# A change to a kernel

A Trainium2 kernel in raw Bass. Each change is traced through the code before it is run; then its result is given, and at the end why.

## The inputs

From the reference program:

~~~python
D_MODEL = 1024
BATCH = 1
SEQ = 2048
DEPTH = 1
CHUNK = 64
EPS = 1e-6
GDN_HEADS = 4
GDN_DK = 128
GDN_DV = 128
GDN_QK_W = GDN_HEADS * GDN_DK
GDN_V_W = GDN_HEADS * GDN_DV
CONV_WIDTH = 4
CONV_CH = 2 * GDN_QK_W + GDN_V_W
ATTN_Q_HEADS = 8
ATTN_KV_HEADS = 2
ATTN_GROUP = ATTN_Q_HEADS // ATTN_KV_HEADS
ATTN_HEAD_DIM = 64
ATTN_Q_W = ATTN_Q_HEADS * ATTN_HEAD_DIM
ATTN_KV_W = ATTN_KV_HEADS * ATTN_HEAD_DIM
WINDOW = 128
WINDOW_CHUNKS = WINDOW // CHUNK
MIX_W = GDN_V_W + ATTN_Q_W
D_FF = 4 * D_MODEL
IN_SIZES = [GDN_QK_W, GDN_QK_W, GDN_V_W, GDN_V_W, GDN_HEADS, GDN_HEADS, ATTN_Q_W, ATTN_KV_W, ATTN_KV_W]
IN_COLS = sum(IN_SIZES)
IN_SPLITS = [sum(IN_SIZES[:i + 1]) for i in range(len(IN_SIZES) - 1)]
kernel_name = 'hybrid_gdn_swa_streaming_block'
_drawn_inputs = setup_inputs
def setup_inputs(seed: int = 0) -> dict:
    key = jax.random.key(seed)
    ks = jax.random.split(key, 16)
    f32 = jnp.float32
    x = jax.random.normal(ks[0], (BATCH, SEQ, D_MODEL), f32)
    norm1_w = 1.0 + 0.02 * jax.random.normal(ks[1], (DEPTH, D_MODEL), f32)
    w_in = jax.random.normal(ks[2], (DEPTH, D_MODEL, IN_COLS), f32) * D_MODEL ** -0.5
    conv_w = jax.random.normal(ks[3], (DEPTH, CONV_WIDTH, CONV_CH), f32) * CONV_WIDTH ** -0.5
    a_log = jnp.log(jax.random.uniform(ks[4], (DEPTH, GDN_HEADS), f32, minval=1.0, maxval=16.0))
    dt = jnp.exp(jax.random.uniform(ks[5], (DEPTH, GDN_HEADS), f32,
                                    minval=float(np.log(1e-3)), maxval=float(np.log(1e-1))))
    dt_bias = dt + jnp.log(-jnp.expm1(-dt))
    gdn_norm_w = 1.0 + 0.02 * jax.random.normal(ks[6], (DEPTH, GDN_DV), f32)
    q_norm_w = 1.0 + 0.02 * jax.random.normal(ks[7], (DEPTH, ATTN_HEAD_DIM), f32)
    k_norm_w = 1.0 + 0.02 * jax.random.normal(ks[8], (DEPTH, ATTN_HEAD_DIM), f32)
    sinks = 0.5 * jax.random.normal(ks[9], (DEPTH, ATTN_Q_HEADS), f32)
    w_out = jax.random.normal(ks[10], (DEPTH, MIX_W, D_MODEL), f32) * MIX_W ** -0.5
    norm2_w = 1.0 + 0.02 * jax.random.normal(ks[11], (DEPTH, D_MODEL), f32)
    w1 = jax.random.normal(ks[12], (DEPTH, D_MODEL, D_FF), f32) * D_MODEL ** -0.5
    w2 = jax.random.normal(ks[13], (DEPTH, D_FF, D_MODEL), f32) * D_FF ** -0.5
    return {'x': x, 'norm1_w': norm1_w, 'w_in': w_in, 'conv_w': conv_w, 'a_log': a_log,
            'dt_bias': dt_bias, 'gdn_norm_w': gdn_norm_w, 'q_norm_w': q_norm_w,
            'k_norm_w': k_norm_w, 'sinks': sinks, 'w_out': w_out, 'norm2_w': norm2_w,
            'w1': w1, 'w2': w2}
def setup_inputs(seed=0):
    import zlib
    import numpy as np
    out = dict(_drawn_inputs(seed))
    spreads = {}
    factors = {'norm1_w': 3.592,
     'gdn_norm_w': 6.614,
     'q_norm_w': 8.0,
     'k_norm_w': 8.0,
     'sinks': 6.464,
     'norm2_w': 10.592}
    for name, (base, spread) in spreads.items():
        noise = np.random.default_rng([zlib.crc32(name.encode()), seed]).standard_normal(out[name].shape)
        drawn = base * np.exp(spread * noise) if base else spread * noise
        out[name] = __import__('jax').numpy.asarray(drawn.astype(out[name].dtype))
    for name, factor in factors.items():
        out[name] = (out[name] * factor).astype(out[name].dtype)
    return out
~~~

## The kernel

This version passes the check below. Parts that the changes do not touch are left out, as marked.

~~~python
import math
from contextlib import ExitStack
import numpy as np
import concourse.bass as bass
from concourse import mybir
F32 = mybir.dt.float32
F32R = mybir.dt.float32r
ALU = mybir.AluOpType
ACT = mybir.ActivationFunctionType
AX = mybir.AxisListType
P = 128
D = 1024
SEQ = 2048
TOK = 512
GROUPS = SEQ // TOK
TILES = TOK // P
KT = D // P
HEADS = 4
PAIRS = 4
HD = 64
KEYS = 192
# ... lines 22 to 28 left out
NORMS = 13
SLOTS = 4
XPARTS = 4
C_N1, C_N2, C_CONV, C_GN, C_QN, C_KN, C_ALOG, C_DT, C_SINK = 0, 8, 16, 64, 65, 66, 67, 68, 69
# ... lines 33 to 38 stand in the diff
    def after(self, g, n):
        return g * (self.per_group * self.step) + n * self.step + self.credit
def build(nc, x, w, par, con, bias, out):
    with ExitStack() as ctx:
        def sb(name, shape, dt=F32, scope=ctx):
            return scope.enter_context(nc.sbuf_tensor(name, shape, dt))
        def signal(name, per_group, credit=0, step=1):
            return Signal(ctx.enter_context(nc.semaphore(name)), per_group, credit, step)
        stage = sb("stage", [P, SLOTS, KT, P])
        w_h = sb("w_h", [P, 2, KT, P], F32R)
        w_l = sb("w_l", [P, 2, KT, P], F32R)
        xs = sb("xs", [P, KT, TOK])
        h_h = sb("h_h", [P, KT, TOK], F32R)
        with ExitStack() as s:
            x_next = sb("x_next", [P, KT, TOK], F32, s)
        h_l = sb("h_l", [P, KT, TOK], F32R)
# ... lines 55 to 61 stand in the diff
        bia = sb("bia", [P, 2, PAIRS, 2, KEYS])
        prm = sb("prm", [P, N_PAR])
        nalog = sb("nalog", [P, 1])
        nsink = sb("nsink", [P, 2 * PAIRS])
        eps = sb("eps", [P, 1])
        att = sb("att", [P, 2, 12])
        sm = sb("sm", [P, TILES, 28])
        with ExitStack() as s:
            ff_h = sb("ff_h", [P, 16, TOK], F32R, s)
            ff_l = sb("ff_l", [P, 16, TOK], F32R, s)
        qkvz = sb("qkvz", [P, 16, TOK])
# ... lines 73 to 82 stand in the diff
        dt_ = sb("dt", [P, 2, HEADS, P])
        at_ = sb("at", [P, 2, HEADS, P])
        xi = sb("xi", [P, 2, HEADS, P])
        ti = sb("ti", [P, 2, HEADS, P])
        kb = sb("kb", [P, 2, HEADS, P])
        qk = sb("qk", [P, 2, HEADS, P])
        with ExitStack() as s:
# ... lines 90 to 92 left out
            ht = sb("ht", [P, 2, TOK], F32, s)
            fb = sb("fb", [P, 2, TOK], F32, s)
            ff = sb("ff", [P, 2, TOK], F32, s)
        ss = sb("ss", [P, 2, 2, KEYS])
# ... lines 97 to 103 stand in the diff
            return ps[:, b, :].rearrange("p (h c) -> p h c", h=HEADS)
        I = cst[:, K_ID, :]
        R64, A4 = slice(0, 64), slice(32, 36)
        X, E, U, L = (rw[R64, i] for i in range(4))
        def wide(v):
# ... lines 109 to 114 stand in the diff
            return m.rearrange("p h c -> p (h c)")
        def per_head(m):
            return m.unsqueeze(1).to_broadcast([P, HEADS, P])
# ... lines 118 to 137 left out
        copied = signal("copied", 6)
        nsq_ready = signal("nsq_ready", NORMS)
        nsum_done = signal("nsum_done", NORMS)
        nln_done = signal("nln_done", NORMS)
        nrr_ready = signal("nrr_ready", NORMS)
        normed = signal("normed", NORMS + 1)
        row_act = signal("row_act", 5)
        row_dve = signal("row_dve", 8 + TILES)
        vt_sum = signal("vt_sum", 1)
        vt_ready = signal("vt_ready", 2)
        B = {n: signal(n, TILES) for n in
             ("p_gr p_br p_gg p_kt p_vt p_kq p_t0 p_wt p_vv p_oo p_su p_on "
              "dta_r d2 db_r at_r x0a x0 qk_r vb_r kb_r kd_r o1 o2 mlo "
              "eg_r dt_r t0 wtc vnc osq_r oln orr mhi qd_r").split()}
        B2 = {n: signal(n, 2) for n in ("c2",)}
        B1 = {n: signal(n, 1) for n in "p_rowt tok ng c1 egt".split()}
# ... lines 154 to 159 left out
        s_ready = signal("s_ready", TILES * HEADS)
        A = {n: signal(n, TILES * PAIRS) for n in
             "p_sc p_pt ss_r amax nmax sdiff den_r rden p_ready es_r ptc".split()}
        p_ov = signal("p_ov", TILES)
        ahi = signal("ahi", TILES)
        alo = signal("alo", TILES)
# ... lines 166 to 186 left out
        def _(pool):
            def load_next(g):
                for i in range(XPARTS):
                    part = slice(i * (KT // XPARTS), (i + 1) * (KT // XPARTS))
# ... lines 191 to 198 left out
                    pool.wait_ge(B["eg_r"].sem, B["eg_r"].after(g, t + 1))
# ... lines 200 to 213 left out
        def _(act):
# ... lines 215 to 228 left out
            def n1_square(g, k):
                part = next_loaded[k // (KT // XPARTS)]
# ... lines 231 to 247 left out
            with act.Fori(0, GROUPS) as g:
# ... lines 249 to 252 left out
                def conv_input(i, s):
# ... lines 254 to 256 left out
                    act.copy(raw[:, s % 2, 0:3], tail[:, i * 4 + s, :]).then_inc(raw_ready.sem, 1)
                    act.wait_ge(raw_ready.sem, raw_ready.after(g, (i * 4 + s) * 3 + 2))
                    act.nop(nofuse=True)
                    act.copy(tail[:, i * 4 + s, :], ps[:, A0 + s % 2, TOK - 3:]).then_inc(raw_ready.sem, 1)
# ... lines 261 to 268 left out
                for m in range(GATE):
# ... lines 270 to 272 left out
                    act.wait_ge(unit_done.sem, unit_done.after(g, CONV + m + 1))
                    act.activation(qkvz[:, 12 + m, :], ps[:, A0 + m % 2, :], ACT.Silu).then_inc(z_ready.sem, 1)
                act.preload_act_table_set("natural_log_exp_and_others")
                def norm_root(n):
                    act.wait_ge(nsum_done.sem, nsum_done.after(g, n + 1))
# ... lines 278 to 283 stand in the diff
                act.copy(rw[0:32, 1], ps[0:32, A0, :]).then_inc(row_act.sem, 1)
                norm_root(0)
                split_hi(g, U_BA, 2)
                act.wait_ge(unit_done.sem, unit_done.after(g, U_AV + 1))
                act.copy(avr[:], ps[:, A0 + 1, :]).then_inc(copied.sem, 1)
                act.wait_ge(row_dve.sem, row_dve.after(g, 1))
                act.wait_ge(row_act.sem, row_act.after(g, 2))
                act.activation(E, E, ACT.Exp, scale=-1.0).then_inc(row_act.sem, 1)
# ... lines 292 to 295 left out
                act.copy(akr[:], ps[:, A0, :]).then_inc(copied.sem, 1)
                act.wait_ge(row_dve.sem, row_dve.after(g, 2))
                act.activation(L, U, ACT.Ln).then_inc(row_act.sem, 1)
                norm_root(3)
                norm_root(4)
                act.copy(vt[:, 0], vt[:, TILES]).then_inc(vt_ready.sem, 1)
                act.wait_ge(vt_ready.sem, vt_ready.after(g, 1))
                act.wait_ge(vt_sum.sem, vt_sum.after(g, 1))
                act.copy(vt[:, 1:], heads(OV)).then_inc(vt_ready.sem, 1)
                for j in range(PAIRS):
                    split_hi(g, U_BA, 4 + j)
                    act.wait_ge(unit_done.sem, unit_done.after(g, U_AQ + j + 1))
                    act.copy(aq[:, j], ps[:, A0 + (U_AQ + j) % 2, :]).then_inc(copied.sem, 1)
                    if j == 0:
                        act.wait_ge(row_dve.sem, row_dve.after(g, 3))
# ... lines 311 to 316 stand in the diff
                    b = n % 2
                    act.wait_ge(A["nmax"].sem, A["nmax"].after(g, n + 1))
                    if n == 0:
                        act.wait_ge(pads.sem, pads.after(g, 1))
                    for e in range(2):
                        act.activation(pp[:, b, e, HD:], ss[:, b, e], ACT.Exp, bias=att[:, b, NMAX][:, e:e + 1],
                                       accum_out=att[:, b, SUM][:, e:e + 1])
                    act.wait_ge(A["sdiff"].sem, A["sdiff"].after(g, n + 1))
                    act.activation(att[:, b, SEXP], att[:, b, SDIF], ACT.Exp).then_inc(A["es_r"].sem, 1)
# ... lines 326 to 374 stand in the diff
                    def out_square(a):
                        w(B["p_oo"], a)
                        act.activation(at_[:, a], heads(ring(a, 0)), ACT.Square).then_inc(B["osq_r"].sem, 1)
                    def out_root(a):
                        w(B["p_on"], a)
                        act.activation(dt_[:, a], heads(PT), ACT.Ln, bias=eps[:, 0:1]).then_inc(B["oln"].sem, 1)
                        w(B["oln"], a)
                        act.activation(dt_[:, a], dt_[:, a], ACT.Exp, scale=-0.5).then_inc(B["orr"].sem, 1)
                    def mix_hi(a):
                        t = 2 * q + a
# ... lines 385 to 390 stand in the diff
                    out_square(1)
                    mix_hi(0)
# ... lines 393 to 402 left out
                for k in range(KT):
                    act.activation(h_h[:, k], xs[:, k], ACT.Copy, scale=prm[:, C_N2 + k:C_N2 + k + 1]).then_inc(N2["hh_ready"].sem, 1)
# ... lines 405 to 435 left out
        def _(dve):
            def own(sig, g, n):
                dve.wait_ge(sig.sem, sig.after(g, n))
# ... lines 439 to 481 left out
            with dve.Fori(0, GROUPS) as g:
# ... lines 483 to 553 left out
                for j in range(PAIRS):
                    split_lo(g, U_BA, 4 + j)
                    norm_apply(5 + 2 * j)
                    norm_square(7 + 2 * j) if 7 + 2 * j < NORMS else None
                    norm_apply(6 + 2 * j) if j < 3 else None
# ... lines 559 to 566 stand in the diff
                    dve.wait_ge(A["p_sc"].sem, A["p_sc"].after(g, n + 1))
# ... lines 568 to 574 stand in the diff
                    own(A["amax"], g, n + 1)
                    sink = nsink[:, 2 * j:2 * j + 2]
                    dve.scalar_tensor_tensor(out=att[:, b, NMAX], in0=att[:, b, MAX], scalar=-1.0,
                                             in1=sink, op0=ALU.mult, op1=ALU.min).then_inc(A["nmax"].sem, 1)
                    own(A["nmax"], g, n + 1)
                    dve.tensor_tensor(att[:, b, SDIF], att[:, b, NMAX], sink, ALU.subtract).then_inc(A["sdiff"].sem, 1)
                def softmax(n):
                    b = n % 2
                    dve.wait_ge(A["es_r"].sem, A["es_r"].after(g, n + 1))
                    dve.tensor_tensor(att[:, b, RDEN], att[:, b, SUM], att[:, b, SEXP], ALU.add).then_inc(A["den_r"].sem, 1)
                    own(A["den_r"], g, n + 1)
                    dve.reciprocal(att[:, b, RDEN], att[:, b, RDEN]).then_inc(A["rden"].sem, 1)
                    own(A["rden"], g, n + 1)
# ... lines 588 to 628 stand in the diff
                        dve.tensor_tensor(d1[:, a], heads(ring(a, 1)), dt_[:, a], ALU.mult).then_inc(B["db_r"].sem, 1)
                        w(B["db_r"], a)
                        w(B["p_gg"], a)
                        dve.tensor_tensor(at_[:, a], heads(ring(a, 0)), d1[:, a], ALU.mult).then_inc(B["at_r"].sem, 1)
                        w(B["at_r"], a)
# ... lines 634 to 655 stand in the diff
                            dve.wait_ge(p_y.sem, p_y.after(g, n + 1))
                            dve.tensor_tensor(flat(d1[:, a])[:, 0:256].rearrange("p (h c) -> p h c", h=HEADS),
# ... lines 658 to 681 stand in the diff
                        dve.wait_ge(s_ready.sem, s_ready.after(g, (t + 1) * HEADS))
                        dve.scalar_tensor_tensor(out=eg[:, a], in0=heads(ring(a, 0)), scalar=prm[:, C_GN:C_GN + 1],
                                                 in1=dt_[:, a], op0=ALU.mult, op1=ALU.mult).then_inc(B["o1"].sem, 1)
                        w(B["o1"], a)
                        dve.tensor_tensor(eg[:, a], eg[:, a], qkvz[:, 12:16, t * P:t * P + P], ALU.mult).then_inc(B["o2"].sem, 1)
                    def mix_lo(a):
                        t = 2 * q + a
                        tile = slice(t * P, t * P + P)
# ... lines 690 to 695 stand in the diff
                    mix_lo(0)
                    gated(1)
                    mix_lo(1)
                dve.wait_ge(x_loaded.sem, x_loaded.after(g, 1))
                for m in range(KT):
                    split_lo(g, U_OUT, m + 1)
                    dve.wait_ge(unit_done.sem, unit_done.after(g, U_OUT + m + 1))
                    dve.tensor_tensor(xs[:, m], ps[:, m % 2, :], xs[:, m], ALU.add).then_inc(res.sem, 1)
                    if m:
                        acc_add(N2, g, m - 1)
                for k in range(KT):
                    dve.wait_ge(N2["hh_ready"].sem, N2["hh_ready"].after(g, k + 1))
                    dve.scalar_tensor_tensor(out=h_l[:, k], in0=xs[:, k], scalar=prm[:, C_N2 + k:C_N2 + k + 1],
                                             in1=h_h[:, k].bitcast(F32), op0=ALU.mult,
                                             op1=ALU.subtract).then_inc(N2["h_ready"].sem, 1)
# ... lines 711 to 759 left out
        def _(pe):
            def mm(o, a, b, start=True, stop=True):
                return pe.matmul(o, a, b, start=start, stop=stop)
            def unit(g, u, n, bank, rhs, start=True, stop=True, first=None, order=range(KT)):
# ... lines 764 to 767 left out
                for k in order:
# ... lines 769 to 772 left out
                    last = mm(o, w_l[:, b, k], r_h(k), False, stop and k == order[-1])
# ... lines 774 to 778 left out
            def mean(N, g):
                pe.wait_ge(N["acc_ready"].sem, N["acc_ready"].after(g, KT))
                mm(ps[:, OV, :], cst[:, K_MEANX, :], acc[:]).then_inc(N["mean_done"].sem, 1)
            mean(N1, 0)
            with pe.Fori(0, GROUPS) as g:
# ... lines 784 to 789 left out
                for m in range(GATE):
                    if m < 2:
                        pe.wait_ge(raw_ready.sem, raw_ready.after(g, (CONV + m) * 3 - 3))
                    else:
                        pe.wait_ge(z_ready.sem, z_ready.after(g, m - 1))
                    unit(g, CONV, m, A0 + m % 2, hid)
                def norm_sum(n):
                    pe.wait_ge(nsq_ready.sem, nsq_ready.after(g, n + 1))
                    mm(ps[:, NS + n % 2, :], cst[:, K_ONE if n < 8 else K_HALF, :], nq[:, n % 2]).then_inc(nsum_done.sem, 1)
                pe.wait_ge(z_ready.sem, z_ready.after(g, 3))
                unit(g, U_BA, 0, A0, hid)
                norm_sum(0)
                pe.wait_ge(z_ready.sem, z_ready.after(g, 4))
                unit(g, U_BA, 1, A0 + 1, hid)
# ... lines 804 to 806 left out
                unit(g, U_BA, 2, A0, hid)
                norm_sum(3)
                norm_sum(4)
                pe.wait_ge(copied.sem, copied.after(g, 1))
# ... lines 811 to 828 stand in the diff
                    o = ps[:, PT, :].rearrange("p (e c k) -> p e c k", e=2, c=2)
                    for e in range(2):
                        for c in range(2):
                            last = pe.transpose(o[:, e, c], pp[:, n % 2, e, c * P:c * P + P], I)
                    last.then_inc(A["p_pt"].sem, 1)
                def ov(n):
                    t, j = n // PAIRS, n % PAIRS
                    pe.wait_ge(A["ptc"].sem, A["ptc"].after(g, n + 1))
                    if n == 0:
                        pe.wait_ge(vt_ready.sem, vt_ready.after(g, 2))
                    if t and j == 0:
                        pe.wait_ge(alo.sem, alo.after(g, t))
                    for e in range(2):
                        r = slice(HD * e, HD * e + HD)
                        for c in range(2):
# ... lines 844 to 898 stand in the diff
                            if l == 0:
                                w(B["t0"], a)
# ... lines 901 to 903 left out
                            o = ps[:, ring(a, 3 * l + (l == 0)), 0:256].rearrange("p (h n b) -> p h n b", h=HEADS, b=2 << l)
                            four(o, lambda o, h: mm(o, at_[:, a, h], first_half(ti[:, a, h], l)), p_y)
# ... lines 906 to 923 stand in the diff
                    def values(a):
                        w(B["wtc"], a)
                        if 2 * q + a:
                            pe.wait_ge(s_ready.sem, s_ready.after(g, (2 * q + a) * HEADS))
# ... lines 928 to 956 stand in the diff
                        pe.wait_ge(alo.sem, alo.after(g, TILES))
                    if k == 0:
                        pe.wait_ge(B["mlo"].sem, B["mlo"].after(g, TILES))
# ... lines 960 to 1081 left out
def kernel(x, norm1_w, w_in, conv_w, a_log, dt_bias, gdn_norm_w, q_norm_w, k_norm_w, sinks, w_out, norm2_w, w1, w2):
# ... lines 1083 to 1087 left out
    con, bias = constants()
# ... lines 1089 to 1101 left out
~~~

## The check

Each version is built for the chip and then run in the instruction-level simulator with its race detector on. The run must end, and the outputs must be finite and agree with the reference within bounds. A version can fail by a data race, a semaphore race, a deadlock, NaN or inf, wrong values, a read of memory that it has not written, or a refusal by the build. The simulator fills memory that was never written with NaN and refuses most reads of bytes that still belong to an earlier tile. The race detector takes semaphore waits and drains, with what follows from them, as order. Queue order serves between TensorE's matmuls and transposes, except in the row-tile case below; on another engine it does not order a compute instruction's write after an earlier compute instruction's read, whatever the distance. It also counts as data races, when nothing orders them, two engines on one PSUM bank and 32-partition quadrant, reads included; two matmuls from different row tiles of one tiling mode into one bank and quadrant; and two Pool instructions in which different Q7 cores both read or both write the same 16 partitions, the cores being counted from each operand's start partition. A wait on an engine's compute instruction covers its earlier compute instructions. Most reads of SBUF or PSUM bytes last written under another tensor's name are refused, padding included.

## Change 1, to the kernel above

~~~diff
--- before.py
+++ after.py
@@ -33,6 +33,14 @@
 N_PAR = C_SINK + 2 * PAIRS
 K_ID, K_ONE, K_MEAN, K_MEANX, K_HALF, K_CAUS, K_M0, K_LEV, K_SEL = 0, 1, 2, 3, 4, 5, 6, 7, 10
 N_CONST = K_SEL + 2 * HEADS
+STEPS = (
+    {"decay": (0,), "gram": (1,), "level0": (2,), "level1": (3,), "level2": (4,), "level3": (5,),
+     "level4": (6,), "level5": (7,), "w": (8,), "value": (9,)},
+    {"before": (10,), "decay": (11,), "gram": (12,), "level1": (13,), "level2": (14,), "level3": (15,),
+     "level4": (16,), "level5": (17,), "w": (18,)},
+)
+def ends_tile(k):
+    return k // PAIRS - 1 if k >= PAIRS and k % PAIRS == 2 else None
 class Signal:
     def __init__(self, sem, per_group, credit=0, step=1):
         self.sem, self.per_group, self.credit, self.step = sem, per_group, credit, step
@@ -55,7 +63,7 @@
         aq = sb("aq", [P, PAIRS, TOK])
         kn = sb("kn", [P, HD + TOK])
         vt = sb("vt", [P, 1 + TILES, P])
-        state = sb("state", [P, HEADS, P])
+        state = sb("state", [P, 2, HEADS, P])
         tail = sb("tail", [P, CONV, 3])
         row = sb("row", [64, TOK])
         cst = sb("cst", [P, N_CONST, P])
@@ -73,10 +81,10 @@
         with ExitStack() as s:
             raw = sb("raw", [P, 2, 3 + TOK], F32, s)
             cy = sb("cy", [P, 2, TOK], F32, s)
+            akr = sb("akr", [P, TOK], F32, s)
+            avr = sb("avr", [P, TOK], F32, s)
             nq = sb("nq", [P, 2, TOK], F32, s)
             rr = sb("rr", [P, 2, TOK], F32, s)
-            akr = sb("akr", [P, TOK], F32, s)
-            avr = sb("avr", [P, TOK], F32, s)
             rw = sb("rw", [P, 4, TOK], F32, s)
         eg = sb("eg", [P, 2, HEADS, P])
         d1 = sb("d1", [P, 2, HEADS, P])
@@ -97,7 +105,7 @@
         pp = sb("pp", [P, 2, 2, 256])
         pts = sb("pts", [P, 2, 2, 2, P])
         ps = ctx.enter_context(nc.psum_tensor("ps", [P, 8, 512], F32))
-        SC0, PT, OV, NS, A0 = 0, 2, 3, 4, 6
+        SC, PT, OV, NS, A0 = 0, 2, 3, 1, 6
         def ring(a, k):
             return 4 + 2 * a + k % 2
         def heads(b):
@@ -109,6 +117,10 @@
             return v.unsqueeze(2).to_broadcast([P, HEADS, P])
         BETA, GC, NGC, DGC, EGC, CB, CD = (slice(4 * i, 4 * i + 4) for i in range(7))
         MAX, NMAX, SUM, SDIF, SEXP, RDEN = (slice(2 * i, 2 * i + 2) for i in range(6))
+        def rows_bank():
+            return ps[:, SC:SC + 2, 2 * P:].rearrange("p b (h c) -> p b h c", h=2)
+        def two_by_two(m):
+            return m.rearrange("p (b h) c -> p b h c", b=2)
         def first_half(m, l):
             return m.rearrange("p (n two b) -> p n two b", two=2, b=2 << l)[:, :, 0, :]
         def flat(m):
@@ -278,6 +290,15 @@
                     act.activation(rr[:, n % 2], ps[:, NS + n % 2, :], ACT.Ln, bias=eps[:, 0:1]).then_inc(nln_done.sem, 1)
                     act.wait_ge(nln_done.sem, nln_done.after(g, n + 1))
                     act.activation(rr[:, n % 2], rr[:, n % 2], ACT.Exp, scale=-0.5).then_inc(nrr_ready.sem, 1)
+                def wt(s, t):
+                    act.wait_ge(s.sem, s.after(g, t + 1))
+                def decay(t):
+                    a = t % 2
+                    wt(B["d2"], t)
+                    act.activation(eg[:, a], heads(ring(a, 0)), ACT.Exp).then_inc(B["eg_r"].sem, 1)
+                    for h in range(HEADS):
+                        e = act.activation(dt_[:, a, h], d1[:, a, h], ACT.Exp, bias=sm[:, t, NGC][:, h:h + 1])
+                    e.then_inc(B["dt_r"].sem, 1)
                 split_hi(g, U_BA, 1)
                 act.wait_ge(unit_done.sem, unit_done.after(g, U_BA + 1))
                 act.activation(X, ps[R64, A0, :], ACT.Identity, bias=prm[R64, C_DT:C_DT + 1]).then_inc(row_act.sem, 1)
@@ -311,6 +332,11 @@
                         act.wait_ge(row_act.sem, row_act.after(g, 4))
                         act.activation(U, L, ACT.Exp, scale=-1.0).then_inc(row_act.sem, 1)
                     norm_root(5 + 2 * j)
+                    if j == PAIRS - 1:
+                        act.wait_ge(B1["tok"].sem, B1["tok"].after(g, 1))
+                        act.activation(sm[:, :, EGC], sm[:, :, GC], ACT.Exp).then_inc(B1["egt"].sem, 1)
+                        act.wait_ge(B1["ng"].sem, B1["ng"].after(g, 1))
+                        decay(0)
                     norm_root(6 + 2 * j)
                 split_hi(g, U_BA, 8)
                 def exps(n):
@@ -326,49 +352,41 @@
                 def pt_copy(n):
                     act.wait_ge(A["p_pt"].sem, A["p_pt"].after(g, n + 1))
                     act.copy(pts[:, n % 2], ps[:, PT, :].rearrange("p (e c k) -> p e c k", e=2, c=2)).then_inc(A["ptc"].sem, 1)
+                def att_out(t):
+                    act.wait_ge(p_ov.sem, p_ov.after(g, t + 1))
+                    act.copy(h_h[:, 4:8, t * P:t * P + P], heads(OV)).then_inc(ahi.sem, 1)
                 for q in range(TILES // 2):
-                    def tick(k):
-                        if 0 <= k - 2 < 2 * PAIRS:
-                            pt_copy(q * 2 * PAIRS + k - 2)
-                        if k < 2 * PAIRS:
-                            exps(q * 2 * PAIRS + k)
-                    def att_out(a):
-                        t = 2 * q + a
-                        act.wait_ge(p_ov.sem, p_ov.after(g, t + 1))
-                        act.copy(h_h[:, 4:8, t * P:t * P + P], heads(OV)).then_inc(ahi.sem, 1)
+                    def attend(stage):
+                        for k in STEPS[q].get(stage, ()):
+                            if 0 <= k - 2 < TILES * PAIRS:
+                                pt_copy(k - 2)
+                            if k < TILES * PAIRS:
+                                exps(k)
+                            if ends_tile(k) is not None:
+                                att_out(ends_tile(k))
                     def w(s, a):
-                        act.wait_ge(s.sem, s.after(g, 2 * q + a + 1))
-                    if q == 0:
-                        act.wait_ge(B1["tok"].sem, B1["tok"].after(g, 1))
-                        act.activation(sm[:, :, EGC], sm[:, :, GC], ACT.Exp).then_inc(B1["egt"].sem, 1)
-                        act.wait_ge(B1["ng"].sem, B1["ng"].after(g, 1))
-                    for a in range(2):
-                        w(B["d2"], a)
-                        act.activation(eg[:, a], heads(ring(a, 0)), ACT.Exp).then_inc(B["eg_r"].sem, 1)
-                        for h in range(HEADS):
-                            e = act.activation(dt_[:, a, h], d1[:, a, h], ACT.Exp, bias=sm[:, 2 * q + a, NGC][:, h:h + 1])
-                        e.then_inc(B["dt_r"].sem, 1)
-                    tick(0)
+                        wt(s, 2 * q + a)
+                    attend("before")
+                    for a in range(1 if q == 0 else 0, 2):
+                        decay(2 * q + a)
+                    attend("decay")
                     pair = slice(2 * q, 2 * q + 2)
                     act.activation(sm[:, pair, CD], sm[:, pair, DGC], ACT.Exp).then_inc(B2["c2"].sem, 1)
+                    attend("gram")
                     for a in range(2):
                         w(B["p_t0"], a)
                         act.copy(ti[:, a], heads(ring(a, 0))).then_inc(B["t0"].sem, 1)
-                    tick(1)
                     for l in range(LEVELS + 1):
                         for a in range(2):
                             if l:
                                 n = q * 2 * LEVELS + 2 * (l - 1) + a
                                 act.wait_ge(p_x.sem, p_x.after(g, n + 1))
                                 act.copy(xi[:, a], heads(ring(a, 3 * l + 1))).then_inc(x_ready.sem, 1)
-                        for k in (2 + 2 * l, 3 + 2 * l):
-                            if k <= 10:
-                                tick(k)
-                            if k in (6, 10):
-                                att_out(k // 10)
+                        attend(f"level{l}")
                     for a in range(2):
                         w(B["p_wt"], a)
                         act.copy(ti[:, a], heads(ring(a, 0))).then_inc(B["wtc"].sem, 1)
+                    attend("w")
                     def v_new(a):
                         w(B["p_vv"], a)
                         act.copy(d1[:, a], heads(ring(a, 1))).then_inc(B["vnc"].sem, 1)
@@ -385,6 +403,7 @@
                         w(B["o2"], a)
                         act.copy(h_h[:, 0:4, t * P:t * P + P], eg[:, a]).then_inc(B["mhi"].sem, 1)
                     v_new(0)
+                    attend("value")
                     out_square(0)
                     v_new(1)
                     out_root(0)
@@ -559,8 +578,28 @@
                     norm_square(8 + 2 * j) if 8 + 2 * j < NORMS else None
                     if j == 1:
                         rows_end()
+                dve.wait_ge(B1["p_rowt"].sem, B1["p_rowt"].after(g, 1))
+                dve.tensor_copy(sm[:, :, 0:8].rearrange("p t (c h) -> p t c h", c=2),
+                                ps[:, OV, 0:256].rearrange("p (t c h) -> p t c h", t=TILES, c=2)[:, :, :, 0:4]
+                                ).then_inc(B1["tok"].sem, 1)
+                own(B1["tok"], g, 1)
+                dve.tensor_scalar(sm[:, :, NGC], sm[:, :, GC], -1.0, None, ALU.mult).then_inc(B1["ng"].sem, 1)
+                def wt(s, t):
+                    dve.wait_ge(s.sem, s.after(g, t + 1))
+                def decay(t):
+                    a = t % 2
+                    wt(B["p_gr"], t)
+                    dve.tensor_tensor(d1[:, a], heads(ring(a, 0)), per_head(cst[:, K_CAUS, :]),
+                                      ALU.add).then_inc(B["dta_r"].sem, 1)
+                    dve.tensor_tensor(sm[:, t, DGC].unsqueeze(2), heads(ring(a, 0))[:, :, P - 1:P],
+                                      sm[:, t, GC].unsqueeze(2), ALU.subtract).then_inc(B["d2"].sem, 1)
+                decay(0)
+                decay(1)
                 norm_apply(12)
                 dve.memset(pp[:, :, :, 0:HD], 0.0).then_inc(pads.sem, 1)
+                own(B1["egt"], g, 1)
+                dve.scalar_tensor_tensor(out=sm[:, :, CB], in0=sm[:, :, EGC], scalar=-1.0, in1=sm[:, :, BETA],
+                                         op0=ALU.mult, op1=ALU.mult).then_inc(B1["c1"].sem, 1)
                 split_lo(g, U_BA, 8)
                 def scores(n):
                     b, j = n % 2, n % PAIRS
@@ -568,7 +607,7 @@
                     var = (g + 3) // 4 if n < PAIRS else 1
                     if n == 0:
                         dve.wait_ge(bias_loaded, 16)
-                    dve.scalar_tensor_tensor(out=ss[:, b], in0=ps[:, SC0:SC0 + 2, 0:KEYS], scalar=HD ** -0.5,
+                    dve.scalar_tensor_tensor(out=ss[:, b], in0=ps[:, SC:SC + 2, 0:KEYS], scalar=HD ** -0.5,
                                              in1=bia[:, var, j], op0=ALU.mult, op1=ALU.add).then_inc(A["ss_r"].sem, 1)
                     own(A["ss_r"], g, n + 1)
                     dve.tensor_reduce(att[:, b, MAX], ss[:, b], AX.X, ALU.max).then_inc(A["amax"].sem, 1)
@@ -588,41 +627,28 @@
                     dve.tensor_tensor(pp[:, b, :, HD:], pp[:, b, :, HD:],
                                       att[:, b, RDEN].unsqueeze(2).to_broadcast([P, 2, KEYS]),
                                       ALU.mult).then_inc(A["p_ready"].sem, 1)
+                def att_out(t):
+                    tile = slice(t * P, t * P + P)
+                    dve.wait_ge(ahi.sem, ahi.after(g, t + 1))
+                    dve.tensor_tensor(h_l[:, 4:8, tile], heads(OV), h_h[:, 4:8, tile].bitcast(F32),
+                                      ALU.subtract).then_inc(alo.sem, 1)
                 for q in range(TILES // 2):
-                    def tick(k):
-                        if k < 2 * PAIRS:
-                            scores(q * 2 * PAIRS + k)
-                        if 0 <= k - 1 < 2 * PAIRS:
-                            softmax(q * 2 * PAIRS + k - 1)
-                    def att_out(a):
-                        t = 2 * q + a
-                        tile = slice(t * P, t * P + P)
-                        dve.wait_ge(ahi.sem, ahi.after(g, t + 1))
-                        dve.tensor_tensor(h_l[:, 4:8, tile], heads(OV), h_h[:, 4:8, tile].bitcast(F32),
-                                          ALU.subtract).then_inc(alo.sem, 1)
+                    def attend(stage):
+                        for k in STEPS[q].get(stage, ()):
+                            if k < TILES * PAIRS:
+                                scores(k)
+                            if 0 <= k - 1 < TILES * PAIRS:
+                                softmax(k - 1)
+                            if ends_tile(k) is not None:
+                                att_out(ends_tile(k))
                     def w(s, a):
-                        dve.wait_ge(s.sem, s.after(g, 2 * q + a + 1))
+                        wt(s, 2 * q + a)
                     def w2(s):
                         dve.wait_ge(s.sem, s.after(g, q + 1))
-                    if q == 0:
-                        dve.wait_ge(B1["p_rowt"].sem, B1["p_rowt"].after(g, 1))
-                        dve.tensor_copy(sm[:, :, 0:8].rearrange("p t (c h) -> p t c h", c=2),
-                                        ps[:, PT, 0:256].rearrange("p (t c h) -> p t c h", t=TILES, c=2)[:, :, :, 0:4]
-                                        ).then_inc(B1["tok"].sem, 1)
-                        own(B1["tok"], g, 1)
-                        dve.tensor_scalar(sm[:, :, NGC], sm[:, :, GC], -1.0, None, ALU.mult).then_inc(B1["ng"].sem, 1)
-                    for a in range(2):
-                        w(B["p_gr"], a)
-                        dve.tensor_tensor(d1[:, a], heads(ring(a, 0)), per_head(cst[:, K_CAUS, :]),
-                                          ALU.add).then_inc(B["dta_r"].sem, 1)
-                        t = 2 * q + a
-                        dve.tensor_tensor(sm[:, t, DGC].unsqueeze(2), heads(ring(a, 0))[:, :, P - 1:P],
-                                          sm[:, t, GC].unsqueeze(2), ALU.subtract).then_inc(B["d2"].sem, 1)
-                    tick(0)
-                    if q == 0:
-                        own(B1["egt"], g, 1)
-                        dve.scalar_tensor_tensor(out=sm[:, :, CB], in0=sm[:, :, EGC], scalar=-1.0, in1=sm[:, :, BETA],
-                                                 op0=ALU.mult, op1=ALU.mult).then_inc(B1["c1"].sem, 1)
+                    attend("before")
+                    for a in range(2 if q else 0):
+                        decay(2 * q + a)
+                    attend("decay")
                     for a in range(2):
                         w(B["p_br"], a)
                         w(B["dt_r"], a)
@@ -634,22 +660,23 @@
                         dve.tensor_tensor(xi[:, a], at_[:, a], per_head(cst[:, K_M0, :]), ALU.mult).then_inc(B["x0a"].sem, 1)
                         w(B["x0a"], a)
                         dve.tensor_tensor(xi[:, a], xi[:, a], per_head(I), ALU.add).then_inc(B["x0"].sem, 1)
+                    attend("gram")
                     for a in range(2):
                         w(B["p_kq"], a)
                         dve.tensor_tensor(qk[:, a], heads(ring(a, 1)), dt_[:, a], ALU.mult).then_inc(B["qk_r"].sem, 1)
-                    def key_value(a):
+                    def value_rows(a):
                         t = 2 * q + a
-                        tile = slice(t * P, t * P + P)
                         w(B["p_vt"], a)
-                        dve.tensor_tensor(qkvz[:, 8:12, tile], heads(OV), wide(sm[:, t, BETA]), ALU.mult).then_inc(B["vb_r"].sem, 1)
+                        dve.tensor_tensor(two_by_two(qkvz[:, 8:12, t * P:t * P + P]), rows_bank(), two_by_two(wide(sm[:, t, BETA])),
+                                          ALU.mult).then_inc(B["vb_r"].sem, 1)
+                    def key_rows(a):
+                        t = 2 * q + a
                         w(B["p_kt"], a)
                         own(B1["c1"], g, 1)
-                        dve.tensor_tensor(kb[:, a], heads(PT), wide(sm[:, t, CB]), ALU.mult).then_inc(B["kb_r"].sem, 1)
+                        dve.tensor_tensor(two_by_two(kb[:, a]), rows_bank(), two_by_two(wide(sm[:, t, CB])), ALU.mult).then_inc(B["kb_r"].sem, 1)
                         w2(B2["c2"])
-                        dve.tensor_tensor(qkvz[:, 4:8, tile], heads(PT), wide(sm[:, t, CD]), ALU.mult).then_inc(B["kd_r"].sem, 1)
-                    key_value(0)
-                    tick(1)
-                    key_value(1)
+                        dve.tensor_tensor(two_by_two(qkvz[:, 4:8, t * P:t * P + P]), rows_bank(), two_by_two(wide(sm[:, t, CD])),
+                                          ALU.mult).then_inc(B["kd_r"].sem, 1)
                     for l in range(LEVELS):
                         for a in range(2):
                             n = q * 2 * LEVELS + 2 * l + a
@@ -658,24 +685,22 @@
                                               ps[:, ring(a, 3 * l + (l == 0)), 0:256].rearrange("p (h c) -> p h c", h=HEADS),
                                               cst_lev(cst, l).unsqueeze(1).to_broadcast([P, HEADS, 64]),
                                               ALU.mult).then_inc(y_ready.sem, 1)
-                        if 2 + 2 * l <= 10:
-                            tick(2 + 2 * l)
-                        if l in (2, 4):
-                            att_out(l // 4)
+                        if l < 4:
+                            (value_rows, key_rows)[l % 2](l // 2)
                         for a in range(2):
                             n = q * 2 * LEVELS + 2 * l + a
                             dve.wait_ge(p_u.sem, p_u.after(g, n + 1))
                             tc = first_half(flat(ti[:, a]), l)
                             dve.tensor_tensor(tc, ps[:, ring(a, 3 * l + 2), 0:256].rearrange("p (n b) -> p n b", b=2 << l),
                                               tc, ALU.add).then_inc(t_ready.sem, 1)
-                        if 3 + 2 * l <= 9:
-                            tick(3 + 2 * l)
+                        attend(f"level{l}")
+                    attend("w")
                     def new_state(a):
                         w(B["p_su"], a)
                         for h in range(HEADS):
-                            dve.scalar_tensor_tensor(out=state[:, h], in0=state[:, h], scalar=eg[:, a, h, P - 1:P],
-                                                     in1=heads(ring(a, 1))[:, h], op0=ALU.mult,
-                                                     op1=ALU.add).then_inc(s_ready.sem, 1)
+                            dve.scalar_tensor_tensor(out=state[:, (a + 1) % 2, h], in0=state[:, a, h],
+                                                     scalar=eg[:, a, h, P - 1:P], in1=heads(ring(a, 1))[:, h],
+                                                     op0=ALU.mult, op1=ALU.add).then_inc(s_ready.sem, 1)
                     def gated(a):
                         t = 2 * q + a
                         w(B["orr"], a)
@@ -690,6 +715,7 @@
                         w(B["mhi"], a)
                         dve.tensor_tensor(h_l[:, 0:4, tile], eg[:, a], h_h[:, 0:4, tile].bitcast(F32),
                                           ALU.subtract).then_inc(B["mlo"].sem, 1)
+                    attend("value")
                     new_state(0)
                     gated(0)
                     new_state(1)
@@ -811,18 +837,40 @@
                 for t in range(TILES):
                     last = pe.transpose(heads(OV)[:, t], avr[:, t * P:t * P + P], I)
                 last.then_inc(vt_sum.sem, 1)
+                def wt(s, t):
+                    pe.wait_ge(s.sem, s.after(g, t + 1))
+                def four(o, f, sig):
+                    for h in range(HEADS):
+                        last = f(o[:, h], h)
+                    last.then_inc(sig.sem, 1)
+                def decay(t):
+                    a, tile = t % 2, row[0:64, t * P:t * P + P]
+                    four(heads(ring(a, 0)), lambda o, h: mm(o, cst[0:64, K_SEL + 4 + h, :], tile), B["p_gr"])
+                    four(heads(ring(a, 1)), lambda o, h: mm(o, cst[0:64, K_SEL + h, :], tile), B["p_br"])
                 for j in range(PAIRS):
                     pe.wait_ge(copied.sem, copied.after(g, j + 1))
                     unit(g, U_BA, 3 + j, A0 + (U_AQ + j) % 2, hid)
                     norm_sum(5 + 2 * j)
+                    if j == PAIRS - 1:
+                        pe.wait_ge(row_dve.sem, row_dve.after(g, row_dve.per_group))
+                        pe.nop(nofuse=True)
+                        for t in range(TILES):
+                            last = pe.transpose(ps[:, OV, 64 * t:64 * t + 64], row[0:64, t * P:(t + 1) * P],
+                                                cst[0:64, K_ID, 0:64])
+                        last.then_inc(B1["p_rowt"].sem, 1)
+                        decay(0)
+                        pe.wait_ge(copied.sem, copied.after(g, 6))
+                        decay(1)
                     norm_sum(6 + 2 * j)
                 def sc(n):
                     t, j = n // PAIRS, n % PAIRS
                     if n:
                         pe.wait_ge(A["ss_r"].sem, A["ss_r"].after(g, n))
+                    if n < PAIRS:
+                        pe.wait_ge(normed.sem, normed.after(g, 11 + n))
                     for e in range(2):
                         r = slice(HD * e, HD * e + HD)
-                        last = mm(ps[:, SC0 + e, 0:KEYS], aq[r, j, t * P:t * P + P], kn[r, t * P:t * P + KEYS])
+                        last = mm(ps[:, SC + e, 0:KEYS], aq[r, j, t * P:t * P + P], kn[r, t * P:t * P + KEYS])
                     last.then_inc(A["p_sc"].sem, 1)
                 def pt(n):
                     pe.wait_ge(A["p_ready"].sem, A["p_ready"].after(g, n + 1))
@@ -844,55 +892,47 @@
                             last = mm(heads(OV)[r, j], vt[:, t + c, r], pts[:, n % 2, e, c], c == 0, c == 1)
                     if j == PAIRS - 1:
                         last.then_inc(p_ov.sem, 1)
-                pe.wait_ge(normed.sem, normed.after(g, NORMS + 1))
-                pe.wait_ge(row_dve.sem, row_dve.after(g, row_dve.per_group))
                 for q in range(TILES // 2):
-                    def tick(k):
-                        if k < 2 * PAIRS:
-                            sc(q * 2 * PAIRS + k)
-                        if 0 <= k - 3 < 2 * PAIRS:
-                            ov(q * 2 * PAIRS + k - 3)
-                        if 0 <= k - 2 < 2 * PAIRS:
-                            pt(q * 2 * PAIRS + k - 2)
+                    def attend(stage):
+                        for k in STEPS[q].get(stage, ()):
+                            if k < TILES * PAIRS:
+                                sc(k)
+                            if 0 <= k - 3 < TILES * PAIRS:
+                                ov(k - 3)
+                            if stage == "before":
+                                w(B["oln"], -1)
+                            if 0 <= k - 2 < TILES * PAIRS:
+                                pt(k - 2)
                     def w(s, a):
-                        pe.wait_ge(s.sem, s.after(g, 2 * q + a + 1))
-                    def four(o, f, sig):
-                        for h in range(HEADS):
-                            last = f(o[:, h], h)
-                        last.then_inc(sig.sem, 1)
+                        wt(s, 2 * q + a)
                     def part(i, a):
                         return qkvz[:, 4 * i:4 * i + 4, (2 * q + a) * P:(2 * q + a + 1) * P]
-                    tick(0)
-                    if q == 0:
-                        for t in range(TILES):
-                            last = pe.transpose(ps[:, PT, 64 * t:64 * t + 64], row[0:64, t * P:(t + 1) * P],
-                                                cst[0:64, K_ID, 0:64])
-                        last.then_inc(B1["p_rowt"].sem, 1)
-                    for a in range(2):
-                        if q:
-                            w(B["o1"], a - 2)
-                        four(heads(ring(a, 0)), lambda o, h: mm(o, cst[0:64, K_SEL + 4 + h, :], row[0:64, (2 * q + a) * P:(2 * q + a + 1) * P]), B["p_gr"])
-                        four(heads(ring(a, 1)), lambda o, h: mm(o, cst[0:64, K_SEL + h, :], row[0:64, (2 * q + a) * P:(2 * q + a + 1) * P]), B["p_br"])
-                    def transposes(a):
-                        four(heads(PT), lambda o, h: pe.transpose(o, part(1, a)[:, h], I), B["p_kt"])
-                        four(heads(OV), lambda o, h: pe.transpose(o, part(2, a)[:, h], I), B["p_vt"])
+                    attend("before")
+                    for a in range(2 if q else 0):
+                        w(B["o1"], a - 2)
+                        decay(2 * q + a)
+                    attend("decay")
                     for a in range(2):
                         w(B["eg_r"], a)
                         four(heads(ring(a, 0)), lambda o, h: mm(o, part(1, a)[:, h], part(1, a)[:, h]), B["p_gg"])
-                    if q == 0:
-                        pe.wait_ge(B1["tok"].sem, B1["tok"].after(g, 1))
-                    else:
-                        w(B["oln"], -1)
-                    transposes(0)
+                    attend("gram")
                     for a in range(2):
                         w(B["db_r"], a)
                         four(heads(ring(a, 1)), lambda o, h: mm(o, part(1, a)[:, h], part(0, a)[:, h]), B["p_kq"])
                     for a in range(2):
                         w(B["x0"], a)
                         four(heads(ring(a, 0)), lambda o, h: pe.transpose(o, xi[:, a, h], I), B["p_t0"])
-                    tick(1)
-                    w(B["kd_r"], 0)
-                    transposes(1)
+                    def token_rows(l):
+                        a, i, sig = l // 2, (2, 1)[l % 2], (B["p_vt"], B["p_kt"])[l % 2]
+                        if l:
+                            w(B["kd_r"], a - 1) if l % 2 == 0 else w(B["vb_r"], a)
+                        n = STEPS[q][f"level{l - 1}" if f"level{l - 1}" in STEPS[q] else "gram"][0] + 1
+                        pe.wait_ge(A["ss_r"].sem, A["ss_r"].after(g, n))
+                        for h in range(HEADS):
+                            last = pe.transpose(rows_bank()[:, h // 2, h % 2], part(i, a)[:, h], I)
+                        last.then_inc(sig.sem, 1)
+                    def rows_out(l):
+                        w((B["vb_r"], B["kd_r"])[l % 2], l // 2)
                     for l in range(LEVELS + 1):
                         n = q * 2 * LEVELS + 2 * l
                         for a in range(2 if l < LEVELS else 0):
@@ -906,18 +946,17 @@
                         for a in range(2 if l else 0):
                             pe.wait_ge(t_ready.sem, t_ready.after(g, n - 2 + a + 1))
                             four(heads(ring(a, 3 * l + 1)), lambda o, h: pe.transpose(o, ti[:, a, h], I), p_x)
-                        if l == 0:
-                            w(B["kd_r"], 1)
-                        if 2 + 2 * l <= 10:
-                            tick(2 + 2 * l)
+                        if l < 4:
+                            token_rows(l)
                         for a in range(2 if l < LEVELS else 0):
                             if l:
                                 pe.wait_ge(x_ready.sem, x_ready.after(g, n - 2 + a + 1))
                             pe.wait_ge(y_ready.sem, y_ready.after(g, n + a + 1))
                             o = ps[:, ring(a, 3 * l + 2), 0:256].rearrange("p (h c) -> p h c", h=HEADS)
                             four(o, lambda o, h: mm(o, xi[:, a, h], flat(d1[:, a])[:, 64 * h:64 * h + 64]), p_u)
-                        if 3 + 2 * l <= 9:
-                            tick(3 + 2 * l)
+                        if l < 4:
+                            rows_out(l)
+                        attend(f"level{l}")
                     for a in range(2):
                         pe.wait_ge(x_ready.sem, x_ready.after(g, (q + 1) * 2 * LEVELS - 1 + a))
                         four(heads(ring(a, 0)), lambda o, h: mm(o, kb[:, a, h], xi[:, a, h]), B["p_wt"])
@@ -928,29 +967,33 @@
                         o = heads(ring(a, 1))
                         for h in range(HEADS):
                             mm(o[:, h], xi[:, a, h], part(2, a)[:, h], True, False)
-                            last = mm(o[:, h], ti[:, a, h], state[:, h], False, True)
+                            last = mm(o[:, h], ti[:, a, h], state[:, a, h], False, True)
                         last.then_inc(B["p_vv"].sem, 1)
                     def state_and_out(a):
                         w(B["vnc"], a)
+                        four(heads(ring(a, 1)), lambda o, h: mm(o, part(1, a)[:, h], d1[:, a, h]), B["p_su"])
                         w(B["qd_r"], a)
                         o = heads(ring(a, 0))
                         for h in range(HEADS):
-                            mm(o[:, h], state[:, h], part(0, a)[:, h], True, False)
+                            mm(o[:, h], state[:, a, h], part(0, a)[:, h], True, False)
                             last = mm(o[:, h], d1[:, a, h], qk[:, a, h], False, True)
                         last.then_inc(B["p_oo"].sem, 1)
-                        four(heads(ring(a, 1)), lambda o, h: mm(o, part(1, a)[:, h], d1[:, a, h]), B["p_su"])
                     def out_mean(a):
                         w(B["osq_r"], a)
                         if a:
                             w(B["oln"], 0)
+                        elif q == 0:
+                            pe.wait_ge(A["ptc"].sem, A["ptc"].after(g, STEPS[q]["value"][0] - 1))
                         mm(ps[:, PT, :], cst[:, K_MEAN, :], flat(at_[:, a])).then_inc(B["p_on"].sem, 1)
+                    attend("w")
                     values(0)
+                    attend("value")
                     state_and_out(0)
                     values(1)
                     out_mean(0)
                     state_and_out(1)
                     out_mean(1)
-                last = pe.transpose(ps[:, SC0, 0:P], I, I)
+                last = pe.transpose(ps[:, SC, 0:P], I, I)
                 last.then_inc(unit_done.sem, 1)
                 def mix_ready(k):
                     if k == HEADS:
~~~

### Trace

1. Hunks in order.
   - `STEPS` and `ends_tile` spread attention steps 0..18 over the stages of both pairs.
   - `state` gains a factor of 2.
   - `akr`/`avr` move ahead of `nq`.
   - `SC, PT, OV, NS, A0 = 0, 2, 3, 1, 6`: the norm sums move from banks 4,5 to 1,2.
   - `rows_bank` names columns 256..511 of banks 0 and 1.
   - ACT: `decay(0)` runs inside the norm loop; `attend` replaces `tick`; `EGC` is formed earlier.
   - DVE: `tok`, `ng`, both decays and `c1` move forward; the row products read `rows_bank`; `new_state` alternates copies.
   - PE: the row transposes go to OV; decays 0 and 1 run before `norm_sum(12)`; the two waits before the q loop are removed; `sc` gains a `normed` wait; `token_rows` is new; `p_su` is issued before `p_oo`.

2. The reordered overlay. In words per partition: raw 0..1029, cy to about 2055, akr to about 2567, avr to about 3079, then nq and rr. `eg` covers 0..1023, `d1` 1024..2047, `dt_` 2048..3071, `at_` 3072..4095. Does the early decay overwrite live input? `eg` and `d1` fall on raw and cy, used by the convolution, which is finished before the attention units. `dt_[:, 0]` falls on cy's end and akr. ACT writes it after `d2`, a DVE increment that comes after the DVE uses of akr. nq and rr, still needed by norm 12, begin beyond `dt_`. `at_` is written by DVE only after `norm_apply(12)`. This overlay closes.

3. The row transposes into OV, bank 3. The previous reader is `act.copy(vt[:, 1:], heads(OV))`. At j=3 PE has passed `copied` 4. ACT increments `copied` for avr, akr, aq0, aq1, and the vt copy stands before aq0. That wait covers the read. `row_dve` at its full count covers the writes of `row`.

4. The decay banks. `decay(0)` uses 4 and 5, which no longer hold norm sums. `decay(1)` uses 6 and 7, the A0 pair, after `pe.wait_ge(copied.sem, copied.after(g, 6))`. The sixth copy is the last aq, so ACT has emptied the A0 banks. Progress: DVE reaches `decay(0)` after `norm_apply(11)`, ACT after `norm_root(11)`, and PE issues it after `norm_sum(11)`. None of the three needs norm 12 yet, so there is no cycle.

5. Norm sums in the new banks. `norm_sum(n)` writes bank 1 + n%2. Norm 0 goes to 1, norm 5 to 2, norm 11 to 2 and norm 12 to 1. For reuse within the loop, norm 12 follows norm 10 in bank 1. Its `nsq_ready` count of 13 comes from DVE at j=2, behind `norm_apply(10)`, which in turn needs ACT's root. That reuse closes.

6. Who uses bank 1 after norm 12? ACT reads it in `act.activation(rr[:, n % 2], ps[:, NS + n % 2, :], ACT.Ln, ...)` with n=12. The next PE write is `sc(0)`, stage "decay" of q=0. Its e=1 matmul writes `ps[:, SC + e, 0:KEYS]`, which is bank 1, columns 0..191, on all 128 output partitions. The Ln reads all 512 columns of the same bank.

7. What orders the two? PE's sequence is `norm_sum(12)`, then q=0: `attend("before")` is empty, `range(2 if q else 0)` is empty, and `attend("decay")` calls `sc(0)`. In it `if n:` is false, so there is no `ss_r` wait. The only wait is `normed.after(g, 11 + n)`, which for g=0, n=0 is 11. The signal has 14 increments per group. `norm_apply(12)` is the last apply on DVE. Thirteen norms and one extra increment put 11 at about norm 9, consistent with aq0 being the ninth index. The body of `norm_apply` is left out, but for the wait to help, a count of 11 would have to follow norm 12's root, and the 14 per group over applies 0..12 do not fit that.

8. Could an earlier PE wait cover the Ln? `copied` 6 is incremented before `norm_root(11)`. `nsq_ready` 13 comes from DVE at j=2. `row_dve` is complete before p_rowt. The Ln itself waits on `nsum_done` 13, incremented by `norm_sum(12)`, so it must come after every PE wait just listed. No semaphore leads from the Ln to PE before `sc(0)`. The removed `normed.after(g, NORMS + 1)` did carry that order: 14 requires `norm_apply(12)`, hence `nrr_ready`, hence the Ln. In the old layout the norm banks were 4 and 5 as well.

9. Is the overlap also real in time? ACT performs `EGC`, one `eg` exponential and four `dt_` exponentials before `norm_root(12)`. PE has `normed` 11 already or nearly, and issues `sc(0)` straight behind `norm_sum(12)`. The write can therefore replace 192 columns of the norm sum before the Ln reads them. At best the two engines meet in one bank × quadrant, which the Trainium skill's PSUM page calls a collision whatever the columns. Queue order on PE says nothing about ACT's read.

10. `sc(1)`..`sc(3)` wait for `ss_r` and `normed` 12..14. Waiting 14 at n=3 comes too late for `sc(0)`. Norm 11 in bank 2 meets no early writer: `pt(0)` needs `p_ready`, produced by DVE after `norm_apply(12)`.

11. The row halves of banks 0 and 1. `token_rows(0)` in q=0 takes `STEPS[0]["gram"][0] + 1` = 2 and waits for two `ss_r`, so scores 0 and 1 have been read. `rows_out(0)` waits for `vb_r` before the next `sc`. At l=3, `kd_r` for a=1 is waited for before step 5's scores. DVE does both the score and the row reads, so no second reading engine enters this alternation. This alternation closes.

12. State copies: tile a reads `state[:, a]` and writes copy `(a + 1) % 2`, so tile 1 returns to copy 0 for the next pair. `values(1)` waits for `s_ready`. `p_su` in ring(a,1) follows `vnc`, which has copied d1 out of that bank. No fault appears there.

13. Weighing: the finding is the unordered pair in bank 1, the ACT Ln of norm 12 against PE's `sc(0)`. It occurs in the first group, before any output, and the missing order holds on every schedule. Altered values could follow, but the detector should report the access first. The forecast is a data race.

Verdict before the run: it fails with a data race (chance of passing: 4 in 100).

### Result

The version failed with a data race.

~~~text
PsumBankConflict: PSUM bank conflict (core 0): Activation READ(ps) and the earlier PE WRITE(ps) both use PSUM bank 1, partitions 0-31, and nothing orders them: the earlier instruction is PE instruction #592 and engine Activation is only synchronized with PE instructions through #590.
Prior Instruction I-4238 :  PE Matmult out=[dt.float32@ps_set+512:[[4096, 128], [1, 192]]] in=[dt.float32@kn_set+36864:[[576, 64], [1, 192]], dt.float32@aq_set+131072:[[2048, 64], [1, 128]]] start_tensor_calc=True stop_tensor_calc=True tile_size=(64, 128) tile_position=(64, 0)  update:S[p_sc]++1
Current Instruction I-821 : ACT Activation wait:S[nsum_done]>=R[Activation_tmp_818] out=[dt.float32@rr_set:[[1024, 128], [1, 512]]] in=[dt.float32@ps_set+512:[[4096, 128], [1, 512]], dt.float32@eps_set:[[1, 128], [1, 1]], 1, 0] func=ActivationFunctionType.Ln  update:S[nln_done]++1
~~~

## Trying a fix

Steps 6 to 8 found this fault. In the message, Activation I-821 is norm 12's Ln, the READ of bank 1; PE #592, I-4238, is `sc(0)`'s e=1 matmul, offset 512, updating `p_sc`. The repair tried here makes `sc(0)` wait for that Ln.

~~~diff
--- before.py
+++ after.py
@@ -869,4 +869,6 @@
                     if n < PAIRS:
                         pe.wait_ge(normed.sem, normed.after(g, 11 + n))
+                    if n == 0:
+                        pe.wait_ge(nln_done.sem, nln_done.after(g, NORMS))
                     for e in range(2):
                         r = slice(HD * e, HD * e + HD)
~~~

The Ln of norm 12 itself raises `nln_done` to its thirteenth count, so `sc(0)` follows the read. `norm_sum(12)` and both decays are already issued, so ACT can reach it without a cycle. The next group's increments follow later PE sums, so the count is safe. The main risk is a second fault among the moved banks and overlays, with left-out lines unseen; the printed ones seem to close. Chance of passing: 82 in 100.

The patched version passed the check.

The pass confirms that waiting for `nln_done` 13 orders norm 12's Ln before `sc(0)` and brings no cycle or second fault in the check; the patched version was not run on a chip. The patch cures the fault by real order. It gives up the overlap of `sc(0)` with that Ln, including the e=0 matmul into bank 0, which had no need of the wait. The early decays and the narrowed `normed` waits remain.

## Why change 1 failed

The deciding rule is that two engines may not use one PSUM bank and quadrant without order, reads included. It stands in the check's description and in the Trainium skill's PSUM page, which reports error 1004 and wrong read data on trn2. Before the change, `normed.after(g, NORMS + 1)` covered every root, and the norm sums shared no bank with a score. On a chip, wrong results or error 1004 are possible; this version was not run on one.

The trace in hindsight. Right cause. Steps 6 to 8 decided it and hold. Step 7 inferred from a count, with the body of `norm_apply` left out, that 11 does not cover norm 12; the message settles that by calling the PE write the earlier instruction. Step 2 leaned on unseen DVE uses of akr, and step 9's timing was a guess when written. The patched version keeps the overlay, the early decays, the shared row halves and the two state copies, and the check found no fault in these parts, which steps 2, 4, 11 and 12 examine. The trace named no second fault, and the patched run showed none.

To carry over. When a broad wait is narrowed or PSUM banks are reassigned, take each engine's last access, read or write, of a bank's old use and find what orders it before another engine's first access of the new use in the same quadrant. Check the wait's count against that last access as well as against the operand being consumed.
